# A change to a kernel

A Trainium2 kernel in raw Bass. Each change is traced through the code before it is run; then its result is given, and at the end why.

## The inputs

From the reference program:

~~~python
D_MODEL = 1024
BATCH = 1
SEQ = 256
DEPTH = 2
N_MIXERS = 3
Q_BLOCK = 128
ROPE_THETA = 500000.0
EPS = 1e-6
MAX_POS_OFFSET = 4096
SB_HEADS = 8
SB_HEAD_DIM = D_MODEL // SB_HEADS
MLA_HEADS = 8
MLA_Q_LORA = 256
MLA_KV_LORA = 128
MLA_NOPE_DIM = 128
MLA_ROPE_DIM = 64
MLA_V_DIM = D_MODEL // MLA_HEADS
DSA_HEADS = 8
DSA_KV_HEADS = 2
DSA_HEAD_DIM = 128
DSA_ROT_DIM = DSA_HEAD_DIM // 4
IDX_HEADS = 8
IDX_DIM = 64
IDX_ROT_DIM = IDX_DIM // 4
DSA_TOPK_MAX = 256
DSA_IN_WIDTH = (DSA_HEADS * DSA_HEAD_DIM + 2 * DSA_KV_HEADS * DSA_HEAD_DIM
                + IDX_HEADS * IDX_DIM + IDX_DIM + IDX_HEADS)
D_FF = 2816
N_EXPERTS = 8
TOP_K = 2
D_FF_EXPERT = 1408
kernel_name = 'hybrid_sb_mla_dsa_moe_adaln'
_drawn_inputs = setup_inputs
def setup_inputs(seed: int = 0) -> dict:
    key = jax.random.key(seed)
    keys = iter(jax.random.split(key, 40))
    def nrm(shape, scale):
        return jax.random.normal(next(keys), shape, jnp.float32) * scale
    def gain(shape):
        return 1.0 + nrm(shape, 0.02)
    d = D_MODEL
    n_a, n_b, n_c = _n_layers_of(N_MIXERS, 0), _n_layers_of(N_MIXERS, 1), _n_layers_of(N_MIXERS, 2)
    n_dense, n_moe = _n_layers_of(2, 0), _n_layers_of(2, 1)
    x = nrm((BATCH, SEQ, d), 1.0)
    c = nrm((BATCH, d), 1.0)
    offset = jax.random.randint(next(keys), (BATCH, 1), 0, MAX_POS_OFFSET, dtype=jnp.int32)
    positions = offset + jnp.arange(SEQ, dtype=jnp.int32)[None, :]
    return {
        'x': x,
        'c': c,
        'positions': positions,
        'ada_w': nrm((DEPTH, d, 6 * d), 0.5 * d ** -0.5),
        'ada_b': nrm((DEPTH, 6 * d), 0.02),
        'norm_g': gain((DEPTH, 4, d)),
        'sb_w_in': nrm((n_a, d, 3 * SB_HEADS * SB_HEAD_DIM), d ** -0.5),
        'sb_w_out': nrm((n_a, SB_HEADS * SB_HEAD_DIM, d), (SB_HEADS * SB_HEAD_DIM) ** -0.5),
        'mla_w_in': nrm((n_b, d, MLA_Q_LORA + MLA_KV_LORA + MLA_ROPE_DIM), d ** -0.5),
        'mla_g_q': gain((n_b, MLA_Q_LORA)),
        'mla_w_q_up': nrm((n_b, MLA_Q_LORA, MLA_HEADS * (MLA_NOPE_DIM + MLA_ROPE_DIM)), MLA_Q_LORA ** -0.5),
        'mla_g_kv': gain((n_b, MLA_KV_LORA)),
        'mla_w_kv_up': nrm((n_b, MLA_KV_LORA, MLA_HEADS * (MLA_NOPE_DIM + MLA_V_DIM)), MLA_KV_LORA ** -0.5),
        'mla_w_out': nrm((n_b, MLA_HEADS * MLA_V_DIM, d), (MLA_HEADS * MLA_V_DIM) ** -0.5),
        'dsa_w_in': nrm((n_c, d, DSA_IN_WIDTH), d ** -0.5),
        'dsa_g_kidx': gain((n_c, IDX_DIM)),
        'dsa_w_out': nrm((n_c, DSA_HEADS * DSA_HEAD_DIM, d), (DSA_HEADS * DSA_HEAD_DIM) ** -0.5),
        'ffn_w_gu': nrm((n_dense, d, 2 * D_FF), d ** -0.5),
        'ffn_w_down': nrm((n_dense, D_FF, d), D_FF ** -0.5),
        'moe_w_router': nrm((n_moe, d, N_EXPERTS), d ** -0.5),
        'moe_b_router': nrm((n_moe, N_EXPERTS), 0.01),
        'moe_w_gu': nrm((n_moe, N_EXPERTS, d, 2 * D_FF_EXPERT), d ** -0.5),
        'moe_w_down': nrm((n_moe, N_EXPERTS, D_FF_EXPERT, d), D_FF_EXPERT ** -0.5),
    }
def setup_inputs(seed=0):
    import zlib
    import numpy as np
    out = dict(_drawn_inputs(seed))
    spreads = {}
    factors = {'mla_g_q': 5.632, 'mla_g_kv': 3.383, 'moe_b_router': 3.139}
    for name, (base, spread) in spreads.items():
        noise = np.random.default_rng([zlib.crc32(name.encode()), seed]).standard_normal(out[name].shape)
        drawn = base * np.exp(spread * noise) if base else spread * noise
        out[name] = __import__('jax').numpy.asarray(drawn.astype(out[name].dtype))
    for name, factor in factors.items():
        out[name] = (out[name] * factor).astype(out[name].dtype)
    return out
~~~

## The kernel

This version passes the check below. Parts that the changes do not touch are left out, as marked.

~~~python
from contextlib import ExitStack
import concourse.bass as bass
from concourse import mybir
F32 = mybir.dt.float32
F32R = mybir.dt.float32r
I32 = mybir.dt.int32
ALU = mybir.AluOpType
ACT = mybir.ActivationFunctionType
AX = mybir.AxisListType
P = 128
T = 256
TC = T // P
D = 1024
DC = D // P
# ... lines 15 to 20 left out
QL, KVL, NOPE, ROPE = 256, 128, 128, 64
HR = ROPE // 2
MLA_IN = QL + KVL + ROPE
QW = NOPE + ROPE
KVW = 2 * P
E = 8
# ... lines 27 to 35 left out
NEG = -1.0e30
# ... lines 37 to 42 left out
NROWS = 21
def trunk(nc, x_d, c_d, pos_d, ada_w, ada_b, norm_g, sb_w_in, sb_w_out, mla_w_in, mla_g_q, mla_w_q_up,
# ... lines 45 to 108 left out
    with ctx:
        cursor = [(nc.sbuf_base + 63) // 32 * 32]
        def sb(name, shape, dt=F32, at=None):
            if at is None:
                at = cursor[0]
                cursor[0] += (4 * piece_elems(shape[1:]) + 31) // 32 * 32
            return nc.alloc_sbuf_tensor_at(name, shape, dt, offset=at)
# ... lines 116 to 120 left out
        xhat = sb("xhat", [P, TC, D])
        hT_at = cursor[0]
        hT_hi = sb("hT_hi", [P, DC, T], F32R)
        hT_lo = sb("hT_lo", [P, DC, T], F32R)
        gate = [sb(f"gate{w}", [P, D]) for w in range(2)]
        rows = sb("rows", [NROWS, D])
        ident = sb("ident", [P, P])
        ones = sb("ones", [P, P])
        neg_ge = sb("neg_ge", [P, P])
        neg_one = sb("neg_one", [P, P])
        before = sb("before", [P, P])
        causal = sb("causal", [P, P])
        cols = sb("cols", [P, DC, NROWS])
        lat_rows = sb("lat_rows", [3, P])
        lat_g = sb("lat_g", [P, 3])
        cond = sb("cond", [P, DC])
        shift = sb("shift", [P, 4, DC])
        scale = sb("scale", [P, 4, DC])
# ... lines 139 to 141 left out
        freq = sb("freq", [1, HR])
        pos_i = sb("pos_i", [P, TC], I32)
        pos_f = sb("pos_f", [P, TC])
        ang = sb("ang", [P, 2, TC, HR])
# ... lines 146 to 166 stand in the diff
        chosen = sb("chosen", [P, 2, TC, E])
        row_f = sb("row_f", [P, 2, TC])
        blank = sb("blank", [P, D])
        row_in = sb("row_in", [P, 2 * TC], I32)
        row_out = sb("row_out", [P, 2 * TC], I32)
        count_f = sb("count_f", [P, 1])
        n_last = sb("n_last", [P, 1], I32)
        acc_at = cursor[0]
        acc = sb("acc", [P, 6 * D])
        base = cursor[0]
        t32 = sb("t32", [P, DC, T], at=base + 36864)
        junk = sb("junk", [P, D], at=base)
        v0 = sb("v0", [P, TC, D], at=base)
        qkT = sb("qkT", [P, SB_H, 2 * T], at=base + 8192)
        stick = [sb(f"stick{g}", [P, 4, 3, P], at=base + 24576 + 6144 * g) for g in range(2)]
        gT_hi = sb("gT_hi", [P, FC, T], F32R, at=base)
        gT_lo = sb("gT_lo", [P, FC, T], F32R, at=base + 22528)
        hid = [sb(f"hid{b}", [P, 2, T], at=xhat_at + 2048 * b) for b in range(2)]
        qn = sb("qn", [P, TC, MLA_H * QW], at=base)
        kvn = sb("kvn", [P, TC, MLA_H * KVW], at=base + 12288)
        lat = sb("lat", [P, TC, QL + KVL], at=base + 28672)
        kr = sb("kr", [P, TC, ROPE], at=base + 31744)
        cT = sb("cT", [P, 3, T], at=base + 32256)
        cT_hi = sb("cT_hi", [P, 3, T], F32R, at=base + 35328)
        cT_lo = sb("cT_lo", [P, 3, T], F32R, at=base + 38400)
        krT = sb("krT", [ROPE, T], at=base + 41472)
        rt = sb("rt", [P, 4, MLA_H, HR], at=xhat_at)
        prob0 = sb("prob0", [P, 4, 3, P], at=base + 35328)
        prob1 = sb("prob1", [P, 4, 3, P], at=base + 28672)
        prob = [prob0, prob1]
        qnT = sb("qnT", [P, MLA_H, T], at=hT_at)
        knT = sb("knT", [P, MLA_H, T], at=hT_at + 8192)
        qrT = sb("qrT", [ROPE, MLA_H, T], at=acc_at)
        nmax = sb("nmax", [P, 2, TC, 4], at=base + 42496)
        psum_p = sb("psum_p", [P, 2, TC, 4], at=base + 42560)
        rsum = sb("rsum", [P, 2, TC, 4], at=base + 42624)
        xe_in = sb("xe_in", [P, D], at=base)
        ysb = sb("ysb", [P, D], at=base + 4096)
        xe32 = sb("xe32", [P, DC, P], at=base + 8192)
        xe_hi = sb("xe_hi", [P, DC, P], F32R, at=base + 12288)
        xe_lo = sb("xe_lo", [P, DC, P], F32R, at=base + 16384)
        eT_hi = sb("eT_hi", [P, EFC, P], F32R, at=base + 20480)
# ... lines 209 to 215 stand in the diff
        NB = 3
        m_hi = w_hi + [sb("m_hi2", [P, PIECE], F32R, at=acc_at + 8192)]
        m_lo = w_lo + [sb("m_lo2", [P, PIECE], F32R, at=acc_at + 16384)]
        x_rows = nc.dram_tensor("x_rows", [(VISITS + 1) * P, D], F32, kind="Internal").ap()
        y_rows = nc.dram_tensor("y_rows", [(VISITS + 1) * P, D], F32, kind="Internal").ap()
        assert base + 45056 <= nc.sbuf_usable_end, (base, nc.sbuf_usable_end)
        ps = ctx.enter_context(nc.psum_tensor("ps", [P, 8, 512], F32))
        def sem(name):
            return ctx.enter_context(nc.semaphore(name))
        landed = [sem(f"landed{r}") for r in range(R)]
        s_x, s_rows, s_small, s_out = sem("s_x"), sem("s_rows"), sem("s_small"), sem("s_out")
# ... lines 227 to 229 left out
        consts, idn = sem("consts"), sem("idn")
# ... lines 231 to 236 left out
        mod_mm, mod_ok = sem("mod_mm"), sem("mod_ok")
# ... lines 238 to 241 left out
        xhat_done = sem("xhat_done")
        tr_done = sem("tr_done")
        t_done, hThi, hTlo = sem("t_done"), sem("hThi"), sem("hTlo")
# ... lines 245 to 252 left out
        lat_ok, lat_T, cT_ok, cThi, cTlo = sem("lat_ok"), sem("lat_T"), sem("cT_ok"), sem("cThi"), sem("cTlo")
        ev_q, ev_kv, rope_ok = sem("ev_q"), sem("ev_kv"), sem("rope_ok")
        qT_mm, qT_ok, kT_mm, kT_ok = sem("qT_mm"), sem("qT_ok"), sem("kT_mm"), sem("kT_ok")
# ... lines 256 to 267 stand in the diff
                                              sem("e_glo"))
        e_y, e_blank = sem("e_y"), sem("e_blank")
        filled, total = [], [0] * R
# ... lines 271 to 285 left out
        def chain(eng, step_sem):
            count = [0]
            def link(ins):
                ins.then_inc(step_sem, 1)
                count[0] += 1
                eng.wait_ge(step_sem, count[0])
            return link
        block = ctx.enter_context(nc.Block())
        @block.sync
        def _(sp):
# ... lines 296 to 302 left out
            sp.wait_ge(consts, 7)
            for rows_d in (x_rows, y_rows):
                sp.dma_start(rows_d.rearrange("(p v) n -> p v n", p=P),
                             blank[:, :].unsqueeze(1).broadcast_to([P, VISITS + 1, D])).then_inc(s_blank, 16)
# ... lines 307 to 318 left out
        def _(pool):
            pool.memset(ones[:, :], 1.0).then_inc(consts, 1)
            pool.memset(neg_one[:, :], -1.0).then_inc(consts, 1)
            pool.memset(blank[:, :], 0.0).then_inc(consts, 1)
            pool.memset(causal[:, :], 0.0).then_inc(consts, 1)
# ... lines 324 to 331 stand in the diff
            pool.affine_select(out=neg_ge[:, :], in_=neg_one[:, :], compare_op=ALU.is_ge, fill=0.0, base=0,
                               pattern=[[-1, P]], channel_multiplier=1).then_inc(consts, 1)
            pool.affine_select(out=before[:, :], in_=ones[:, :], compare_op=ALU.is_gt, fill=0.0, base=0,
# ... lines 335 to 340 stand in the diff
                    for b in (0, 2):
                        pool.affine_select(out=stick[g][:, :, b, :], in_=stick[g][:, :, b, :], compare_op=ALU.is_gt,
                                           fill=0.0, base=0, pattern=[[0, 4], [1, P]], channel_multiplier=-1)\
# ... lines 344 to 346 left out
            for r in range(2):
                for c in range(TC):
                    n = TC * r + c
                    pool.indirect_dma_start(x_rows, bass.IndirectOffsetOnAxis(ap=row_in[:, n:n + 1], axis=0),
                                            xhat[:, c, :], None).then_inc(s_rows_x, 16)
# ... lines 352 to 374 left out
        def _(act):
            link = chain(act, act_step)
            act.dma_start(x[:, :, :], x_d[0].rearrange("(c p) n -> p c n", p=P)).then_inc(s_x, 16)
            act.dma_start(lat_rows[0:2, :], mla_g_q[0].rearrange("(k n) -> k n", n=P)).then_inc(s_lat, 16)
            act.dma_start(lat_rows[2:3, :], mla_g_kv).then_inc(s_lat, 16)
            act.dma_start(freq[:, :], inv_freq).then_inc(s_lat, 16)
# ... lines 381 to 388 stand in the diff
                if m >= 2:
                    act.wait_ge(used, m - 1)
                cols_n = piece_elems(stream[n][3])
                act.activation(w_hi[m % 2][:, 0:cols_n], ring[n % R][:, 0:cols_n], ACT.Copy).then_inc(hi_done, 1)
# ... lines 393 to 419 left out
            def modulated_hi(v):
                for b in range(4):
                    act.wait_ge(t_done, 4 * v + b + 1)
                    act.activation(hT_hi[:, 2 * b:2 * b + 2, :], t32[:, 2 * b:2 * b + 2, :], ACT.Copy)\
                        .then_inc(hThi, 1)
            def gain(n, w, b0):
                act.wait_ge(gate_mm, n + 1)
                act.activation(gate[w][:, :].rearrange("p (a b) -> p a b", a=2), ps[:, b0:b0 + 2, :],
                               ACT.Copy).then_inc(gain_ok, 1)
            def head_hi(g, n):
                act.wait_ge(pv_mm, n + 1)
                act.activation(hT_hi[:, 4 * g:4 * g + 4, :], ps[:, 4 * g:4 * g + 4, 0:T], ACT.Copy).then_inc(oT_hi, 1)
            act.wait_ge(consts, 1)
            warm(ACT.Silu)
            act.wait_ge(cols_ok, 1)
            act.activation(cond[:, :], cols[:, :, COND_ROW], ACT.Silu).then_inc(cond_ok, 1)
# ... lines 436 to 454 left out
            for g in range(6):
# ... lines 456 to 459 left out
                for b in range(2):
                    if g < 4:
                        s, h = g // 2, 4 * (g % 2) + 2 * b
                        act.activation(qkT[:, h:h + 2, s * T:(s + 1) * T],
                                       ps[:, 2 * g + b, :].rearrange("p (a t) -> p a t", a=2), ACT.Copy,
                                       scale=(float(P) ** -0.5 if s == 0 else 1.0)).then_inc(ev_qkv, 1)
# ... lines 466 to 491 left out
            def g_hi(j):
                act.wait_ge(hid_ok, j + 1)
                act.activation(gT_hi[:, 2 * j:2 * j + 2, :], hid[j % 2][:, :, :], ACT.Copy).then_inc(gThi, 1)
# ... lines 495 to 527 left out
            act.activation(cT_hi[:, :, :], cT[:, :, :], ACT.Copy).then_inc(cThi, 1)
            hi(M + 4)
            for u in range(2):
                act.wait_ge(used, M + 3 + u)
                for c in range(TC):
                    for s in range(2):
                        act.activation(qn[:, c, u * 768 + s * 384:u * 768 + (s + 1) * 384],
                                       ps[:, 4 * (1 - u) + 2 * c + s, 0:384], ACT.Copy,
                                       scale=float(QW) ** -0.5).then_inc(ev_q, 1)
            act.wait_ge(used, M + 5)
            for c in (1, 0):
                for s in range(4):
                    act.activation(kvn[:, c, s * 512:(s + 1) * 512], ps[:, 4 * c + s, :], ACT.Copy).then_inc(ev_kv, 1)
            act.wait_ge(qT_mm, 1)
            act.activation(qnT[:, :, :].rearrange("p (b a) t -> p b (a t)", b=4), ps[:, 4:8, :], ACT.Copy)\
                .then_inc(qT_ok, 1)
            act.wait_ge(rT_mm, 1)
            act.activation(qrT[:, :, :].rearrange("p (b a) t -> p b (a t)", b=4), ps[0:ROPE, 4:8, :], ACT.Copy)\
# ... lines 546 to 555 left out
                                   accum_out=psum_p[:, g, 1, h:h + 1]).then_inc(exp_ok, 1)
            for g in range(2):
                head_hi(g, 2 + g)
            for k in range(2, 4):
# ... lines 560 to 567 stand in the diff
                n_c = piece_elems(expert_piece(0, k % NK)[1])
                act.activation(m_hi[k % NB][:, 0:n_c], ring[(N0 + k) % R][:, 0:n_c], ACT.Copy).then_inc(hi_done, 1)
            ehi(0, 0)
            ehi(0, 1)
            warm(ACT.Exp)
            act.wait_ge(lg_mm, 1)
            act.wait_ge(wt_a, 1)
            act.activation(wt[:, 1, :], diff[:, :], ACT.Exp).then_inc(wt_ok, 1)
# ... lines 576 to 578 left out
            def x_half(n, b):
                act.wait_ge(e_xT, n + b + 1)
                for a in range(4):
                    k = 4 * b + a
                    ins = act.activation(xe32[:, k, :], ps[:, 1 + 2 * b, a * P:(a + 1) * P], ACT.Identity,
                                         scale=scale[:, 3, k:k + 1], bias=shift[:, 3, k:k + 1])
                ins.then_inc(e_t, 1)
                act.wait_ge(e_t, n + b + 1)
                act.activation(xe_hi[:, 4 * b:4 * b + 4, :], xe32[:, 4 * b:4 * b + 4, :], ACT.Copy).then_inc(e_xhi, 1)
            def y_out(n):
                act.wait_ge(used, n)
                act.activation(ysb[:, :].rearrange("p (a b) -> p a b", a=2), ps[:, 6:8, :], ACT.Copy).then_inc(e_y, 1)
# ... lines 591 to 595 left out
            def visit_hi(i, more):
# ... lines 597 to 601 left out
                def eg_hi(j):
                    act.wait_ge(e_hidT, EG * i + j + 1)
                    act.activation(eT_hi[:, f0[j]:f0[j] + EW[j], :].rearrange("p a b -> p (a b)"),
                                   ps[:, 2 * j, 0:gw[j]], ACT.Copy).then_inc(e_ghi, 1)
# ... lines 606 to 640 left out
        def _(dve):
            link = chain(dve, dve_step)
            pieces = [0]
            def lo(m):
# ... lines 645 to 649 left out
                dve.tensor_tensor(w_lo[m % 2][:, 0:cols_n], ring[n % R][:, 0:cols_n],
                                  w_hi[m % 2][:, 0:cols_n].bitcast(F32), ALU.subtract).then_inc(freed, 1)
            def ada(count):
                for _ in range(count):
# ... lines 654 to 659 left out
                    if k == 0:
                        dve.tensor_scalar(dst, ring[n % R][:, :], cond[:, 0:1], None, ALU.mult).then_inc(freed, 1)
                    else:
                        dve.wait_ge(freed, n)
                        dve.scalar_tensor_tensor(dst, ring[n % R][:, :], cond[:, k:k + 1], dst, ALU.mult,
                                                 ALU.add).then_inc(freed, 1)
            def mean_square(u, c, width):
                dve.wait_ge(ss_done, TC * u + c + 1)
                dve.tensor_scalar(ssq[:, u, c:c + 1], ssq[:, u, c:c + 1], 1.0 / width, EPS, ALU.mult, ALU.add)\
# ... lines 669 to 676 left out
            def normalise(u):
                if u == 0:
                    dve.wait_ge(s_x, 16)
                for c in range(TC):
                    rms(u, c, D)
                    dve.tensor_scalar(xhat[:, c, :], x[:, c, :], rstd[:, u, c:c + 1], None, ALU.mult)\
                        .then_inc(xhat_done, 1)
            def modulated(v, between=()):
                def cut(b):
                    dve.wait_ge(hThi, 4 * v + b + 1)
                    dve.tensor_tensor(hT_lo[:, 2 * b:2 * b + 2, :], t32[:, 2 * b:2 * b + 2, :],
                                      hT_hi[:, 2 * b:2 * b + 2, :].bitcast(F32), ALU.subtract).then_inc(hTlo, 1)
                for b in range(4):
                    dve.wait_ge(tr_done, 4 * v + b + 1)
                    for a in range(2):
                        k = 2 * b + a
                        ins = dve.tensor_scalar(t32[:, k, :], ps[:, b, a * T:(a + 1) * T], scale[:, v, k:k + 1],
                                                shift[:, v, k:k + 1], ALU.mult, ALU.add)
                    ins.then_inc(t_done, 1)
# ... lines 696 to 706 stand in the diff
            def gate_rows(n, w, b0):
                dve.wait_ge(gain_ok, n + 1)
                dve.wait_ge(gate_mm, n + 1)
                g = gate[w][:, :].rearrange("p (a b) -> p a b", a=2)
                dve.tensor_tensor(g, ps[:, b0:b0 + 2, :], g, ALU.mult).then_inc(gate_ok, 1)
            def residual(q, u, srcs, w):
                for c in range(TC):
                    rms(u, c, D)
                    dst, g = xhat[:, c, :], gate[w][:, :]
                    if len(srcs[c].shape) == 3:
                        dst, g = (a.rearrange("p (a b) -> p a b", a=2) for a in (dst, g))
                    link(dve.scalar_tensor_tensor(dst, srcs[c], rstd[:, u, c:c + 1], g, ALU.mult, ALU.mult))
                    dve.tensor_tensor(x[:, c, :], x[:, c, :], xhat[:, c, :], ALU.add).then_inc(x_done, 1)
                dve.wait_ge(x_done, TC * (q + 1))
            def head_lo(g, n):
                dve.wait_ge(oT_hi, n + 1)
                dve.tensor_tensor(hT_lo[:, 4 * g:4 * g + 4, :], ps[:, 4 * g:4 * g + 4, 0:T],
                                  hT_hi[:, 4 * g:4 * g + 4, :].bitcast(F32), ALU.subtract).then_inc(oT_lo, 1)
            dve.wait_ge(rowsT, 1)
            dve.tensor_copy(cols[:, :, :], ps[:, 5, 0:DC * NROWS].rearrange("p (k r) -> p k r", k=DC)).then_inc(cols_ok, 1)
# ... lines 727 to 729 left out
            ada(DC - 2)
            lo(0)
            mod_cols(0, 4)
            modulated(0)
# ... lines 734 to 739 left out
            dve.wait_ge(s_small, 48)
# ... lines 741 to 788 left out
            def g_lo(j):
                dve.wait_ge(gThi, j + 1)
                dve.tensor_tensor(gT_lo[:, 2 * j:2 * j + 2, :], hid[j % 2][:, :, :],
                                  gT_hi[:, 2 * j:2 * j + 2, :].bitcast(F32), ALU.subtract).then_inc(gTlo, 1)
            for j in range(FG):
# ... lines 794 to 800 left out
                dve.tensor_tensor(hid[j % 2][:, :, :], hid[j % 2][:, :, :],
                                  ps[:, 2 * (j % 2) + 1, :].rearrange("p (a t) -> p a t", a=2), ALU.mult)\
# ... lines 803 to 814 left out
            lo(M)
            residual(1, 3, [ps[:, 0:2, :], ps[:, 2:4, :]], 1)
            normalise(4)
# ... lines 818 to 823 stand in the diff
                for u, c, width in latents:
                    part(u, c, width)
            dve.wait_ge(rstd_done, TC * 7)
            for c in range(TC):
                dve.tensor_scalar(lat[:, c, 0:QL], ps[:, c, 0:QL], rstd[:, 5, c:c + 1], None, ALU.mult)
                dve.tensor_scalar(lat[:, c, QL:QL + KVL], ps[:, c, QL:QL + KVL], rstd[:, 6, c:c + 1], None, ALU.mult)
                ins = dve.tensor_copy(kr[:, c, :], ps[:, c, QL + KVL:MLA_IN])
            ins.then_inc(lat_ok, 1)
            gate_rows(2, 0, 4)
            lo(M + 3)
            dve.wait_ge(lat_T, 1)
            for k in range(3):
# ... lines 836 to 843 stand in the diff
            def rotate(x1, x2, cos, sin, t):
                dve.tensor_tensor(t[0], x1, cos, ALU.mult)
                dve.tensor_tensor(t[1], x2, sin, ALU.mult)
                dve.tensor_tensor(t[2], x2, cos, ALU.mult)
                link(dve.tensor_tensor(t[3], x1, sin, ALU.mult))
                dve.tensor_tensor(x1, t[0], t[1], ALU.subtract)
                return dve.tensor_tensor(x2, t[2], t[3], ALU.add)
            for c in range(TC):
                link(rotate(kr[:, c, 0:HR], kr[:, c, HR:ROPE], trig[:, 0, c, :], trig[:, 1, c, :],
                            [rt[:, n, 0, :] for n in range(4)]))
            dve.wait_ge(ev_q, 8)
            for c in range(TC):
                q = qn[:, c, :].rearrange("p (h w) -> p h w", h=MLA_H)
                cos, sin = (trig[:, s, c, :].unsqueeze(1).broadcast_to([P, MLA_H, HR]) for s in range(2))
                ins = rotate(q[:, :, NOPE:NOPE + HR], q[:, :, NOPE + HR:QW], cos, sin, [rt[:, n, :, :] for n in range(4)])
                if c + 1 < TC:
                    link(ins)
# ... lines 861 to 864 left out
            dve.tensor_copy(krT[:, :], ps[0:ROPE, 0, 0:T]).then_inc(rT_d, 1)
# ... lines 866 to 868 left out
            for g in range(2):
# ... lines 870 to 872 left out
                link(dve.tensor_tensor(prob[g][:, :, 0, :], sc[:, :, 0, :],
                                       causal[:, :].unsqueeze(1).broadcast_to([P, 4, P]), ALU.add))
                link(dve.tensor_tensor(prob[g][:, :, 2, :], sc[:, :, 2, :],
                                       causal[:, :].unsqueeze(1).broadcast_to([P, 4, P]), ALU.add))
                dve.tensor_reduce(nmax[:, g, 0, :], prob[g][:, :, 0, :], AX.X, ALU.max, negate=True)
                dve.tensor_reduce(nmax[:, g, 1, :], prob[g][:, :, 1:3, :].rearrange("p h b n -> p h (b n)"), AX.X,
                                  ALU.max, negate=True).then_inc(smax_ok, 1)
            for g in range(2):
                dve.wait_ge(exp_ok, 8 * (g + 1))
                link(dve.reciprocal(rsum[:, g, :, :], psum_p[:, g, :, :]))
                dve.tensor_tensor(prob[g][:, :, 0, :], prob[g][:, :, 0, :],
                                  rsum[:, g, 0, :].unsqueeze(2).broadcast_to([P, 4, P]), ALU.mult)
                late = prob[g][:, :, 1:3, :].rearrange("p h b n -> p h (b n)")
                dve.tensor_tensor(late, late, rsum[:, g, 1, :].unsqueeze(2).broadcast_to([P, 4, 2 * P]),
                                  ALU.mult).then_inc(prob_ok, 1)
# ... lines 888 to 891 left out
            for g in range(2):
                head_lo(g, 2 + g)
            lo(M + 2)
# ... lines 895 to 904 stand in the diff
                dve.tensor_tensor(m_lo[k % NB][:, 0:n_c], ring[(N0 + k) % R][:, 0:n_c],
# ... lines 906 to 944 stand in the diff
            link(dve.tensor_scalar(wt[:, 0, :], wt[:, 1, :], 1.0, None, ALU.add))
            link(dve.reciprocal(wt[:, 0, :], wt[:, 0, :]))
            link(dve.tensor_tensor(wt[:, 1, :], wt[:, 1, :], wt[:, 0, :], ALU.mult))
            def x_lo(n, b):
                dve.wait_ge(e_xhi, n + b + 1)
                dve.tensor_tensor(xe_lo[:, 4 * b:4 * b + 4, :], xe32[:, 4 * b:4 * b + 4, :],
                                  xe_hi[:, 4 * b:4 * b + 4, :].bitcast(F32), ALU.subtract).then_inc(e_xlo, 1)
# ... lines 952 to 958 left out
            def visit_lo(i, more):
                def times_up(j):
                    dve.wait_ge(e_sil, EG * i + j + 1)
                    dve.tensor_tensor(ehid[j % 2][:, 0:gw[j]], esil[j % 2][:, 0:gw[j]], ps[:, 2 * j + 1, 0:gw[j]],
                                      ALU.mult).then_inc(e_hid, 1)
                def eg_lo(j):
# ... lines 965 to 967 left out
                    dve.tensor_tensor(out, ps[:, 2 * j, 0:gw[j]], hi, ALU.subtract).then_inc(e_glo, 1)
# ... lines 969 to 990 left out
            for c in range(TC):
                dve.wait_ge(s_yof, 64)
                link(dve.tensor_scalar(macc[:, c, :], y_of[:, 0, c, :], wt[:, 0, c:c + 1], None, ALU.mult))
                dve.scalar_tensor_tensor(macc[:, c, :], y_of[:, 1, c, :], wt[:, 1, c:c + 1], macc[:, c, :], ALU.mult,
                                         ALU.add).then_inc(comb_ok, 1)
# ... lines 996 to 999 left out
        def _(pe):
# ... lines 1001 to 1020 left out
            def product_T(m, k0, b0, begin, end):
# ... lines 1022 to 1024 left out
                for f in range(4):
                    o = ps[:, b0 + f // 2, (f % 2) * T:(f % 2 + 1) * T]
                    for k in range(4):
                        w_h, w_l = bh[:, k, f * P:(f + 1) * P], bl[:, k, f * P:(f + 1) * P]
                        pe.matmul(o, w_h, hT_lo[:, k0 + k, :], start=(begin and k == 0 and f % 2 == 0), stop=False,
                                  skip_group_check=True)
                        pe.matmul(o, w_h, hT_hi[:, k0 + k, :], start=False, stop=False, skip_group_check=True)
                        ins = pe.matmul(o, w_l, hT_hi[:, k0 + k, :], start=False,
                                        stop=(end and k == 3 and f % 2 == 1), skip_group_check=True)
                ins.then_inc(used, 1)
            def transpose_xhat(v):
                for c in range(TC):
                    pe.wait_ge(xhat_done, TC * v + c + 1)
                    for b in range(4):
                        for a in range(2):
                            k = 2 * b + a
                            ins = pe.transpose(ps[:, b, a * T + c * P:a * T + (c + 1) * P],
# ... lines 1042 to 1052 stand in the diff
            def gate_spread(l, w, b0):
                s = 3 * w + 2
                for a in range(2):
                    pe.matmul(ps[:, b0 + a, :], ones[:, :], acc[:, s * D + a * 512:s * D + (a + 1) * 512],
                              start=True, stop=False)
                    pe.matmul(ps[:, b0 + a, :], ident[0:NROWS, 6 * l + s:6 * l + s + 1].to_broadcast([NROWS, P]),
                              rows[0:NROWS, a * 512:(a + 1) * 512], start=False, stop=True)
                for a in range(2):
                    r = 12 + 4 * l + 2 * w + 1
                    ins = pe.matmul(ps[:, b0 + 2 + a, :], ident[0:NROWS, r:r + 1].to_broadcast([NROWS, P]),
                                    rows[0:NROWS, a * 512:(a + 1) * 512], start=True, stop=True)
                ins.then_inc(gate_mm, 1)
            def ada_ready(l, thirds):
                pe.wait_ge(freed, ada_no[(l, thirds, DC - 1)] + 1)
            def bank(base_, step):
                return lambda c: ps[:, base_ + step * c, :]
            pe.wait_ge(idn, 1)
            pe.wait_ge(consts, 10)
            pe.wait_ge(s_rows, 16 * 3)
            for k in range(DC):
                ins = pe.transpose(ps[:, 5, k * NROWS:(k + 1) * NROWS], rows[0:NROWS, k * P:(k + 1) * P],
                                   ident[0:NROWS, 0:NROWS])
            ins.then_inc(rowsT, 1)
            transpose_xhat(0)
            def keep_clock(n):
                for _ in range(n):
                    pe.matmul(ps[:, 7, 0:P], ones[:, :], ones[:, :], start=True, stop=True)
            for k in range(3, DC):
# ... lines 1081 to 1085 left out
            for g in range(4):
                for h in range(2):
                    if g == 0:
                        pe.wait_ge(hTlo, 2 * h + 2)
                    if g == 2:
                        pe.wait_ge(mod_ok, 1)
                    product_T(2 * g + h, 4 * h, 2 * g, h == 0, h == 1)
                if g == 0:
                    pe.wait_ge(s_lat, 48)
                    pe.matmul(ps[:, 6, 0:HR], ones[0:1, :], freq[0:1, :], start=True, stop=True)
                    pe.transpose(ps[:, 6, HR:HR + 3], lat_rows[0:3, :], ident[0:3, 0:3]).then_inc(freqT, 1)
# ... lines 1097 to 1139 left out
            product(M + 1, 4, [(0, 512, bank(5, 2))], hT_hi, hT_lo, True, False)
# ... lines 1141 to 1143 left out
            product(M + 2, 0, [(0, 512, bank(4, 2))], hT_hi, hT_lo, False, True)
            ada_ready(0, 1)
            gate_spread(0, 0, 0)
            product(M + 3, 0, [(0, 512, bank(5, 2))], hT_hi, hT_lo, False, True, True)
            ada_ready(0, 2)
            pe.wait_ge(gate_ok, 1)
            mod_columns(1, 0)
            pe.wait_ge(mod_ok, 2)
# ... lines 1152 to 1154 left out
            for j in range(FG):
                if j >= 2:
                    pe.wait_ge(hid_ok, j - 1)
                for h in range(2):
                    if j == 0:
                        pe.wait_ge(hTlo, 6 + 2 * h)
# ... lines 1161 to 1163 left out
            halves = [(0, 512, bank(0, 2)), (512, 512, bank(1, 2))]
            for d in range(FG):
                pe.wait_ge(gTlo, d + 1)
                product(M + d, 2 * d, halves, gT_hi, gT_lo, d == 0, d == FG - 1, d == FG - 1)
# ... lines 1168 to 1179 stand in the diff
                for c in range(TC):
# ... lines 1181 to 1189 stand in the diff
            n = no_of[M + 4]
            pe.wait_ge(freed, n + 1)
            for c in range(TC):
                for s in range(4):
# ... lines 1194 to 1198 left out
            for h in range(MLA_H):
                for c in range(TC):
                    ins = pe.transpose(ps[:, 4 + h // 2, (h % 2) * T + c * P:(h % 2) * T + (c + 1) * P],
                                       qn[:, c, h * QW:h * QW + NOPE], ident[:, :])
            ins.then_inc(qT_mm, 1)
            pe.wait_ge(ev_kv, 8)
            for h in range(MLA_H):
                for c in range(TC):
                    ins = pe.transpose(ps[:, h // 2, (h % 2) * T + c * P:(h % 2) * T + (c + 1) * P],
                                       kvn[:, c, h * KVW:h * KVW + NOPE], ident[:, :])
# ... lines 1209 to 1211 left out
            for h in range(MLA_H):
                for c in range(TC):
                    ins = pe.transpose(ps[0:ROPE, 4 + h // 2, (h % 2) * T + c * P:(h % 2) * T + (c + 1) * P],
                                       qn[:, c, h * QW + NOPE:(h + 1) * QW], ident[:, :])
            ins.then_inc(rT_mm, 1)
            pe.wait_ge(kT_ok, 1)
            for c in range(TC):
                ins = pe.transpose(ps[0:ROPE, 0, c * P:(c + 1) * P], kr[:, c, :], ident[:, :])
# ... lines 1220 to 1222 left out
            for g in range(2):
                for h in range(4 * g, 4 * g + 4):
                    for q0, o, keys in ((0, ps[:, h, 0:P], P), (P, ps[:, h, P:3 * P], T)):
# ... lines 1226 to 1228 left out
            for g in range(2):
                pe.wait_ge(prob_ok, g + 1)
                for h in range(4):
                    for b in range(3):
                        ins = pe.transpose(ps[:, 4 * g + h, b * P:(b + 1) * P], prob[g][:, h, b, :], ident[:, :])
# ... lines 1234 to 1236 left out
                weighted_values(g, prob, lambda c, h: kvn[:, c, h * KVW + NOPE:(h + 1) * KVW])
            pe.wait_ge(oT_lo, 4)
            M = first["mla_out"]
# ... lines 1240 to 1268 stand in the diff
            def turn_x(n, b):
                for a in range(4):
                    k = 4 * b + a
                    ins = pe.transpose(ps[:, 1 + 2 * b, a * P:(a + 1) * P], xe_in[:, k * P:(k + 1) * P], ident[:, :])
# ... lines 1273 to 1383 left out
~~~

## The check

Each version is built for the chip and then run in the instruction-level simulator with its race detector on. The run must end, and the outputs must be finite and agree with the reference within bounds. A version can fail by a data race, a semaphore race, a deadlock, NaN or inf, wrong values, a read of memory that it has not written, or a refusal by the build. The simulator fills memory that was never written with NaN and refuses most reads of bytes that still belong to an earlier tile.

## Change 1, to the kernel above

~~~diff
--- before.py
+++ after.py
@@ -146,21 +146,21 @@
         turns = sb("turns", [P, 2, TC, HR])
         trig = sb("trig", [P, 2, TC, HR])
         wr = sb("wr", [P, DC, E])
-        wr_hi = sb("wr_hi", [P, DC, E], F32R)
-        wr_lo = sb("wr_lo", [P, DC, E], F32R)
-        br = sb("br", [E, 1])
+        wr_mod = sb("wr_mod", [P, DC, E])
+        br = sb("br", [1, E])
+        lg_add = sb("lg_add", [P, E])
+        ones_r = sb("ones_r", [P, P], F32R)
+        before_r = sb("before_r", [P, P], F32R)
         lg = sb("lg", [P, TC, E])
-        top8 = sb("top8", [P, TC, 8])
-        eq = sb("eq", [P, TC, E])
-        eight = sb("eight", [P, E])
-        kmax = sb("kmax", [P, TC, 8])
-        one1 = sb("one1", [P, TC, E])
-        one2 = sb("one2", [P, TC, E])
-        lg2 = sb("lg2", [P, TC, E])
-        top8b = sb("top8b", [P, TC, 8])
+        earlier = sb("earlier", [P, E, E])
+        above = sb("above", [P, TC, E, E])
+        level = sb("level", [P, TC, E, E])
+        rank = sb("rank", [P, TC, E])
+        one = sb("one", [P, 2, TC, E])
+        gap = sb("gap", [P, TC, E])
         diff = sb("diff", [P, TC])
         wt = sb("wt", [P, 2, TC])
-        member = sb("member", [P, TC, E])
+        member = sb("member", [P, TC, E], F32R)
         row_of = sb("row_of", [P, E])
         over = sb("over", [P, TC, E])
         place = sb("place", [P, TC, E])
@@ -209,7 +209,7 @@
         eT_lo = sb("eT_lo", [P, EFC, P], F32R, at=base + 26112)
         esil = [sb(f"esil{b}", [P, 512], at=base + 31744 + 2048 * b) for b in range(2)]
         ehid = [sb(f"ehid{b}", [P, 512], at=base + 35840 + 2048 * b) for b in range(2)]
-        lgT = sb("lgT", [E, T], at=acc_at + 2048)
+        xT32 = sb("xT32", [P, TC, DC, P], at=base + 36864)
         mjunk = sb("mjunk", [P, D], at=acc_at + 4096)
         y_of = sb("y_of", [P, 2, TC, D], at=hT_at)
         macc = sb("macc", [P, TC, D], at=base)
@@ -256,12 +256,13 @@
         rT_mm, rT_a, rT_d = sem("rT_mm"), sem("rT_a"), sem("rT_d")
         s_mm, smax_ok, exp_ok, prob_ok, pT_mm, pT_ok = (sem("s_mm"), sem("smax_ok"), sem("exp_ok"),
                                                         sem("prob_ok"), sem("pT_mm"), sem("pT_ok"))
+        xr_mm, xr_a, xr_d, bias_mm, bias_ok, mod_r = (sem("xr_mm"), sem("xr_a"), sem("xr_d"), sem("bias_mm"),
+                                                      sem("bias_ok"), sem("mod_r"))
         lg_mm, wt_a, wt_ok, member_ok, pos_mm, visit_ok = (sem("lg_mm"), sem("wt_a"), sem("wt_ok"),
                                                            sem("member_ok"), sem("pos_mm"), sem("visit_ok"))
         row_ok, s_rows_x, s_xe, comb_ok = sem("row_ok"), sem("s_rows_x"), sem("s_xe"), sem("comb_ok")
         s_blank = sem("s_blank")
         s_y, s_ylast, s_yof = sem("s_y"), sem("s_ylast"), sem("s_yof")
-        wr_cut, lgT_mm, lgT_ok = sem("wr_cut"), sem("lgT_mm"), sem("lgT_ok")
         dve_step, act_step = sem("dve_step"), sem("act_step")
         e_xT, e_t, e_xhi, e_xlo = sem("e_xT"), sem("e_t"), sem("e_xhi"), sem("e_xlo")
         e_sil, e_hid, e_hidT, e_ghi, e_glo = (sem("e_sil"), sem("e_hid"), sem("e_hidT"), sem("e_ghi"),
@@ -324,8 +325,7 @@
             pool.memset(ident[:, :], 0.0).then_inc(consts, 1)
             pool.iota(row_of[:, :], pattern=[[P, E]], base=0, channel_multiplier=0,
                       allow_small_or_imprecise_dtypes=True).then_inc(consts, 1)
-            pool.iota(eight[:, :], pattern=[[-1, E]], base=E, channel_multiplier=0,
-                      allow_small_or_imprecise_dtypes=True).then_inc(consts, 1)
+            pool.memset(earlier[:, :, :], 1.0).then_inc(consts, 1)
             pool.wait_ge(consts, 7)
             pool.affine_select(out=ident[:, :], in_=ident[:, :], compare_op=ALU.not_equal, fill=1.0, base=0,
                                pattern=[[-1, P]], channel_multiplier=1).then_inc(idn, 1)
@@ -335,6 +335,8 @@
                                pattern=[[1, P]], channel_multiplier=-1).then_inc(consts, 1)
             pool.affine_select(out=causal[:, :], in_=causal[:, :], compare_op=ALU.is_ge, fill=NEG, base=0,
                                pattern=[[-1, P]], channel_multiplier=1).then_inc(consts, 1)
+            pool.affine_select(out=earlier[:, :, :], in_=earlier[:, :, :], compare_op=ALU.is_gt, fill=0.0, base=0,
+                               pattern=[[1, E], [-1, E]], channel_multiplier=0).then_inc(consts, 1)
             for n, g in enumerate((1, 0)):
                 for ready, masked in ((sp_ok, sp_masked), (a_ok, a_masked)):
                     pool.wait_ge(ready, n + 1)
@@ -381,8 +383,7 @@
             act.dma_start(pos_i[:, :], pos_d[0].rearrange("(c p) -> p c", p=P),
                           allow_slow_non_contiguous=True).then_inc(s_small, 16)
             act.dma_start(wr[:, :, :], w_router[0].rearrange("(k p) n -> p k n", p=P)).then_inc(s_small, 16)
-            act.dma_start(br[:, :], b_router.rearrange("o e -> e o"), allow_slow_non_contiguous=True)\
-                .then_inc(s_small, 16)
+            act.dma_start(br[:, :], b_router).then_inc(s_small, 16)
             def hi(m):
                 n = no_of[m]
                 wait_piece(act, n)
@@ -560,8 +561,10 @@
                 hi(M + k)
             warm(ACT.Sqrt)
             branch_squares(8, 7, 0, M + 3, mjunk)
-            modulated_hi(3)
-            act.activation(wr_hi[:, :, :], wr[:, :, :], ACT.Copy).then_inc(wr_cut, 1)
+            for c in range(TC):
+                act.wait_ge(xr_mm, 2 * c + 1)
+                act.activation(xT32[:, c, 0:4, :].rearrange("p k n -> p (k n)"), ps[:, 2 * c, :], ACT.Copy)\
+                    .then_inc(xr_a, 1)
             def ehi(i, k):
                 wait_expert_piece(act, i, k)
                 act.wait_ge(used, M0 + max(k - NB + 1, 0) + NK * i)
@@ -696,11 +699,11 @@
                     if b:
                         cut(b - 1)
                 cut(3)
-            def mod_cols(v, b):
+            def mod_cols(v, b, at=0):
                 l, w = divmod(v, 2)
                 dve.wait_ge(mod_mm, v + 1)
-                dve.tensor_tensor(shift[:, v, :], ps[:, b, 0:DC], cols[:, :, 6 * l + 3 * w], ALU.add)
-                link(dve.tensor_tensor(scale[:, v, :], ps[:, b, DC:2 * DC], cols[:, :, 6 * l + 3 * w + 1], ALU.add))
+                dve.tensor_tensor(shift[:, v, :], ps[:, b, at:at + DC], cols[:, :, 6 * l + 3 * w], ALU.add)
+                link(dve.tensor_tensor(scale[:, v, :], ps[:, b, at + DC:at + 2 * DC], cols[:, :, 6 * l + 3 * w + 1], ALU.add))
                 dve.scalar_tensor_tensor(scale[:, v, :], scale[:, v, :], 1.0, cols[:, :, 12 + 4 * l + 2 * w],
                                          ALU.add, ALU.mult).then_inc(mod_ok, 1)
                 dve.wait_ge(mod_ok, v + 1)
@@ -818,6 +821,7 @@
             mod_cols(2, 4)
             modulated(2)
             lo(M + 1)
+            mod_cols(3, 5)
             lo(M + 2)
             latents = [(u, c, width) for u, width in ((5, QL), (6, KVL)) for c in range(TC)]
             for part in (mean_square, inverse_root):
@@ -836,8 +840,14 @@
                 ins = dve.tensor_scalar(cT[:, k, :], ps[:, 2 + k // 2, (k % 2) * T:(k % 2 + 1) * T], lat_g[:, k:k + 1],
                                         None, ALU.mult)
             ins.then_inc(cT_ok, 1)
+            dve.tensor_tensor(wr_mod[:, :, :], wr[:, :, :], scale[:, 3, :].unsqueeze(2).broadcast_to([P, DC, E]), ALU.mult)\
+                .then_inc(mod_r, 1)
             dve.wait_ge(cThi, 1)
             dve.tensor_tensor(cT_lo[:, :, :], cT[:, :, :], cT_hi[:, :, :].bitcast(F32), ALU.subtract).then_inc(cTlo, 1)
+            dve.wait_ge(bias_mm, 1)
+            dve.tensor_copy(lg_add[:, :], ps[:, 0, MLA_IN:MLA_IN + E]).then_inc(bias_ok, 1)
+            dve.tensor_copy(ones_r[:, :], ones[:, :])
+            dve.tensor_copy(before_r[:, :], before[:, :]).then_inc(mod_r, 1)
             lo(M + 4)
             dve.wait_ge(trig_ok, 1)
             dve.wait_ge(lat_ok, 1)
@@ -895,10 +905,9 @@
             lo(M + 3)
             residual(2, 7, [ps[:, 0:2, :], ps[:, 2:4, :]], 0)
             normalise(8)
-            mod_cols(3, 4)
-            modulated(3)
-            dve.wait_ge(wr_cut, 1)
-            dve.tensor_tensor(wr_lo[:, :, :], wr[:, :, :], wr_hi[:, :, :].bitcast(F32), ALU.subtract).then_inc(wr_cut, 1)
+            for c in range(TC):
+                dve.wait_ge(xr_mm, 2 * c + 2)
+                dve.tensor_copy(xT32[:, c, 4:8, :].rearrange("p k n -> p (k n)"), ps[:, 2 * c + 1, :]).then_inc(xr_d, 1)
             def elo(i, k):
                 dve.wait_ge(hi_done, M0 + k + 1 + NK * i)
                 n_c = piece_elems(expert_piece(0, k % NK)[1])
@@ -906,39 +915,40 @@
                                   m_hi[k % NB][:, 0:n_c].bitcast(F32), ALU.subtract).then_inc(freed, 1)
             elo(0, 0)
             elo(0, 1)
-            dve.wait_ge(lgT_mm, 1)
-            dve.tensor_scalar(lgT[:, :], ps[0:E, 2, 0:T], br[:, 0:1], None, ALU.add).then_inc(lgT_ok, 1)
             dve.wait_ge(lg_mm, 1)
-            link(dve.tensor_copy(lg[:, :, :], ps[:, 2, 0:TC * E].rearrange("p (c e) -> p c e", c=TC)))
-            def best(logits, top, one):
-                def both(step):
-                    step(0)
-                    link(step(1))
-                both(lambda c: dve.max(top[:, c, :], logits[:, c, :]))
-                both(lambda c: dve.scalar_tensor_tensor(eq[:, c, :], logits[:, c, :], top[:, c, 0:1], eight[:, :],
-                                                        ALU.is_equal, ALU.mult))
-                both(lambda c: dve.max(kmax[:, c, :], eq[:, c, :]))
-                both(lambda c: dve.tensor_scalar(one[:, c, :], eq[:, c, :], kmax[:, c, 0:1], None, ALU.is_equal))
-            best(lg, top8, one1)
-            link(dve.scalar_tensor_tensor(lg2[:, :, :].rearrange("p c e -> p (c e)"),
-                                          one1[:, :, :].rearrange("p c e -> p (c e)"), NEG,
-                                          lg[:, :, :].rearrange("p c e -> p (c e)"), ALU.mult, ALU.add))
-            best(lg2, top8b, one2)
-            dve.tensor_tensor(member[:, :, :], one1[:, :, :], one2[:, :, :], ALU.add).then_inc(member_ok, 1)
-            dve.tensor_tensor(diff[:, :], top8b[:, :, 0], top8[:, :, 0], ALU.subtract).then_inc(wt_a, 1)
+            dve.wait_ge(bias_ok, 1)
+            link(dve.tensor_tensor(lg[:, :, :], ps[:, 0, 0:TC * E].rearrange("p (c e) -> p c e", c=TC),
+                                   lg_add[:, :].unsqueeze(1).broadcast_to([P, TC, E]), ALU.add))
+            other = lg[:, :, :].unsqueeze(2).broadcast_to([P, TC, E, E])
+            own = lg[:, :, :].unsqueeze(3).broadcast_to([P, TC, E, E])
+            for c in range(TC):
+                dve.tensor_tensor(level[:, c, :, :], other[:, c, :, :], own[:, c, :, :], ALU.is_ge)
+            for c in range(TC):
+                ins = dve.tensor_tensor(above[:, c, :, :], other[:, c, :, :], own[:, c, :, :], ALU.is_gt)
+            link(ins)
+            link(dve.tensor_tensor(level[:, :, :, :], level[:, :, :, :],
+                                   earlier[:, :, :].unsqueeze(1).broadcast_to([P, TC, E, E]), ALU.mult))
+            link(dve.tensor_tensor(above[:, :, :, :], above[:, :, :, :], level[:, :, :, :], ALU.max))
+            link(dve.tensor_reduce(rank[:, :, :], above[:, :, :, :], AX.X, ALU.add))
+            dve.tensor_scalar(member[:, :, :], rank[:, :, :], 2.0, None, ALU.is_lt).then_inc(member_ok, 1)
+            for r in range(2):
+                ins = dve.tensor_scalar(one[:, r, :, :], rank[:, :, :], float(r), None, ALU.is_equal)
+            link(ins)
+            link(dve.tensor_tensor(gap[:, :, :], one[:, 1, :, :], one[:, 0, :, :], ALU.subtract))
+            link(dve.tensor_tensor(gap[:, :, :], gap[:, :, :], lg[:, :, :], ALU.mult))
+            dve.tensor_reduce(diff[:, :], gap[:, :, :], AX.X, ALU.add).then_inc(wt_a, 1)
             dve.wait_ge(pos_mm, 1)
-            dve.wait_ge(member_ok, 1)
-            where = ps[:, 2, 32:32 + TC * E].rearrange("p (c e) -> p c e", c=TC)
+            where = ps[:, 0, 32:32 + TC * E].rearrange("p (c e) -> p c e", c=TC)
             dve.tensor_scalar(over[:, :, :], where, float(CAP), float((E - 1) * CAP), ALU.is_ge, ALU.mult)
             link(dve.tensor_tensor(place[:, :, :], where, row_of[:, :].unsqueeze(1).broadcast_to([P, TC, E]), ALU.add))
             link(dve.tensor_tensor(place[:, :, :], place[:, :, :], over[:, :, :], ALU.add))
-            dve.tensor_tensor(chosen[:, 0, :, :], one1[:, :, :], place[:, :, :], ALU.mult)
-            link(dve.tensor_tensor(chosen[:, 1, :, :], one2[:, :, :], place[:, :, :], ALU.mult))
+            link(dve.tensor_tensor(chosen[:, :, :, :], one[:, :, :, :],
+                                   place[:, :, :].unsqueeze(1).broadcast_to([P, 2, TC, E]), ALU.mult))
             link(dve.tensor_reduce(row_f[:, :, :], chosen[:, :, :, :], AX.X, ALU.add))
             rows_flat = row_f[:, :, :].rearrange("p r c -> p (r c)")
             dve.tensor_copy(row_in[:, :], rows_flat).then_inc(row_ok, 1)
             dve.tensor_scalar(row_out[:, :], rows_flat, float(P), None, ALU.add).then_inc(row_ok, 1)
-            link(dve.tensor_reduce(count_f[:, :], ps[:, 2, 48:48 + E], AX.X, ALU.max))
+            link(dve.tensor_reduce(count_f[:, :], ps[:, 0, 48:48 + E], AX.X, ALU.max))
             link(dve.tensor_scalar(count_f[:, :], count_f[:, :], float(CAP), float(E), ALU.is_gt, ALU.mult))
             dve.tensor_scalar(n_last[:, :], count_f[:, :], float(E - 1), None, ALU.add).then_inc(visit_ok, 1)
             dve.wait_ge(wt_ok, 1)
@@ -1042,11 +1052,11 @@
                                                xhat[:, c, k * P:(k + 1) * P], ident[:, :])
                         if c + 1 == TC:
                             ins.then_inc(tr_done, 1)
-            def mod_columns(v, b):
+            def mod_columns(v, b, at=0):
                 l, w = divmod(v, 2)
                 for s in range(2):
                     for k in range(DC):
-                        ins = pe.matmul(ps[:, b, s * DC + k:s * DC + k + 1],
+                        ins = pe.matmul(ps[:, b, at + s * DC + k:at + s * DC + k + 1],
                                         acc[:, (3 * w + s) * D + k * P:(3 * w + s) * D + (k + 1) * P],
                                         ones[:, 0:1], start=True, stop=True)
                 ins.then_inc(mod_mm, 1)
@@ -1168,12 +1178,13 @@
             ada_ready(1, 2)
             pe.wait_ge(gate_ok, 2)
             mod_columns(2, 4)
+            mod_columns(3, 5)
             transpose_xhat(2)
             M = first["mla_in"]
             for h in range(2):
                 pe.wait_ge(hTlo, 10 + 2 * h)
                 product(M + h, 4 * h, [(0, MLA_IN, lambda c: ps[:, c, 0:MLA_IN])], hT_hi, hT_lo, h == 0, h == 1)
-            pe.wait_ge(mod_ok, 3)
+            pe.wait_ge(mod_ok, 4)
             gate_spread(1, 0, 4)
             pe.wait_ge(lat_ok, 1)
             for k in range(3):
@@ -1181,9 +1192,16 @@
                     ins = pe.transpose(ps[:, 2 + k // 2, (k % 2) * T + c * P:(k % 2) * T + (c + 1) * P],
                                        lat[:, c, k * P:(k + 1) * P], ident[:, :])
             ins.then_inc(lat_T, 1)
+            pe.wait_ge(s_small, 48)
+            for k in range(DC):
+                pe.matmul(ps[:, 0, MLA_IN:MLA_IN + E], shift[:, 3, k:k + 1].to_broadcast([P, P]), wr[:, k, :],
+                          start=(k == 0), stop=False)
+            pe.matmul(ps[:, 0, MLA_IN:MLA_IN + E], ones[0:1, :], br[0:1, :], start=False, stop=True).then_inc(bias_mm, 1)
             pe.wait_ge(cTlo, 1)
             pe.wait_ge(gate_ok, 3)
             for u in range(2):
+                if u == 1:
+                    pe.wait_ge(bias_ok, 1)
                 product(M + 2 + u, 0, [(s * 384, 384, lambda c, s=s, u=u: ps[:, 4 * (1 - u) + 2 * c + s, 0:384])
                                        for s in range(2)], cT_hi, cT_lo, True, True)
             pe.wait_ge(ev_q, 8)
@@ -1240,29 +1258,30 @@
             for g in range(2):
                 for h in range(2):
                     product(M + 2 * g + h, 4 * h, [(0, 512, bank(g, 2))], hT_hi, hT_lo, h == 0, h == 1, g + h == 2)
-            mod_columns(3, 4)
-            transpose_xhat(3)
-            pe.wait_ge(hTlo, 16)
-            pe.wait_ge(wr_cut, 2)
-            for k in range(DC):
-                for a in (wr_lo, wr_hi):
-                    for b in (hT_lo, hT_hi):
-                        ins = pe.matmul(ps[0:E, 2, 0:T], a[:, k, :], b[:, k, :],
-                                        start=(k == 0 and a is wr_lo and b is hT_lo),
-                                        stop=(k == DC - 1 and a is wr_hi and b is hT_hi))
-            ins.then_inc(lgT_mm, 1)
-            pe.wait_ge(lgT_ok, 1)
-            for c in range(TC):
-                ins = pe.transpose(ps[:, 2, c * E:(c + 1) * E], lgT[:, c * P:(c + 1) * P], ident[0:E, 0:E])
+            for c in range(TC):
+                pe.wait_ge(xhat_done, TC * 3 + c + 1)
+                for b in range(2):
+                    for a in range(4):
+                        k = 4 * b + a
+                        ins = pe.transpose(ps[:, 2 * c + b, a * P:(a + 1) * P], xhat[:, c, k * P:(k + 1) * P], ident[:, :])
+                    ins.then_inc(xr_mm, 1)
+            pe.wait_ge(mod_r, 2)
+            for c in range(TC):
+                pe.wait_ge(xr_a, c + 1)
+                for k in range(DC):
+                    if k == 4:
+                        pe.wait_ge(xr_d, c + 1)
+                    ins = pe.matmul(ps[:, 0, c * E:(c + 1) * E], xT32[:, c, k, :], wr_mod[:, k, :],
+                                    start=(k == 0), stop=(k == DC - 1))
             ins.then_inc(lg_mm, 1)
             pe.wait_ge(member_ok, 1)
             for c in range(TC):
-                o = ps[:, 2, 32 + c * E:32 + (c + 1) * E]
+                o = ps[:, 0, 32 + c * E:32 + (c + 1) * E]
                 if c:
-                    pe.matmul(o, ones[:, :], member[:, 0, :], start=True, stop=False)
-                pe.matmul(o, before[:, :], member[:, c, :], start=(c == 0), stop=True)
-            for c in range(TC):
-                ins = pe.matmul(ps[:, 2, 48:48 + E], ones[:, :], member[:, c, :], start=(c == 0), stop=(c == TC - 1))
+                    pe.matmul(o, ones_r[:, :], member[:, 0, :], start=True, stop=False)
+                pe.matmul(o, before_r[:, :], member[:, c, :], start=(c == 0), stop=True)
+            for c in range(TC):
+                ins = pe.matmul(ps[:, 0, 48:48 + E], ones_r[:, :], member[:, c, :], start=(c == 0), stop=(c == TC - 1))
             ins.then_inc(pos_mm, 1)
             pe.wait_ge(mod_ok, 4)
             gate_spread(1, 1, 4)
~~~

### Trace

1. Hunks in diff order.
 - Allocations: `wr_hi`/`wr_lo` and the top8/eq family go. `wr_mod`, `br [1,E]`, `lg_add`, `ones_r`, `before_r`, `earlier`, `above`, `level`, `rank`, `one` and `gap` come, and `member` becomes F32R.
 - `lgT` goes; `xT32` comes at base+36864.
 - Semaphores: `xr_mm`, `xr_a`, `xr_d`, `bias_mm`, `bias_ok`, `mod_r` in; `wr_cut`, `lgT_mm`, `lgT_ok` out.
 - Pool: the `eight` iota becomes a memset of `earlier`, plus a later affine_select on `consts`.
 - ACT: the `br` DMA changes; `modulated_hi(3)` becomes two copies into `xT32`.
 - DVE: `mod_cols` gains `at`, `mod_cols(3, 5)` moves earlier; `wr_mod`, `lg_add` and F32R copies are added; ranking is rewritten; PSUM reads move from bank 2 to bank 0.
 - PE: `mod_columns(3, 5)` moves earlier, a bias group goes to bank 0 columns 448:456, and transposes, logits and positions use banks 0 to 3.

2. Space. Growth is 1856 bytes per partition: 256+32+32+512+512+256+512+512+64+128+64 added beside the removed 512+32+480. The total cannot be formed because ring lines are left out. `xT32` takes 2·8·128·4 = 8192 bytes, ending at base+45056, exactly the asserted extent.

3. `consts`. The initial seven increments remain seven, with the memset in place of the iota. Then come `neg_ge` 8, `before` 9, `causal` 10, `earlier` 11. PE's wait of 10 still covers `before` and `ones`. Does anything order DVE's read of `earlier` after increment 11? DVE has no printed wait on 11. The affine_select stands before the stick loop on Pool, whose masks feed layer 0 attention, and those consumers lie far upstream of routing. Its in-place input is closed by `pool.wait_ge(consts, 7)`. The Trainium skill's GPSIMD page warns that consecutive Pool instructions are not a barrier between cores; here each core rewrites its own partitions, and a later mask's completion needs every core to have passed the earlier instruction.

4. Early modulation columns. PE runs `mod_columns(2, 4)` then `mod_columns(3, 5)`. v=3 reads acc columns 3D to 5D; `ada_ready(1, 2)` waits for the last third. Bank 5: could an earlier reader be alive? `pe.wait_ge(gate_ok, 2)` follows DVE's gate evacuation, which waited for `gain_ok`; the FFN products use banks 0 to 3. DVE reads bank 4 while PE writes bank 5, so they are different banks. DVE's `mod_cols(3, 5)` waits `mod_mm` 4, which PE supplies without needing it. PE then waits `mod_ok` 4 before `gate_spread(1, 0, 4)` reuses bank 5. DVE's preceding `lo(M + 1)` feeds the product that PE needs, so no cycle forms.

5. Bias. PE has passed `lat_ok` 1, issued after the DVE reads of banks 0 and 1, themselves after the ACT squares through `rstd_done`. PE waits `s_small` 48: pos, `wr` and `br`, three DMAs of 16. The eight matmuls broadcast a shift column as stationary, K=128, M=128, N=8; the ninth adds `ones[0:1]` by `br[0:1]`. Columns 448 to 455 fit in 512, and start is only at k=0. DVE reads bank 0 after `bias_mm`; PE meanwhile writes banks 4 to 7 for u=0, and u=1 returns to banks 0 to 3 only after `bias_ok` 1. PE's bias waits for nothing DVE does after `cT_ok`, so DVE's wait cannot close a loop.

6. `wr_mod`: DVE has waited `s_small` 48 earlier and `mod_ok` 4 inside `mod_cols`. `mod_r` reaches 1 there and 2 after `before_r`; `ones_r` is between them on the same in-order engine. PE waits 2. DVE reads `ones` and `before` after `bias_mm`, which PE sent after its own `consts` 10.

7. Transposes. PE waits `xhat_done` 7 then 8, as the removed block did. Increments: c=0 gives 1 for bank 0 and 2 for bank 1; c=1 gives 3 for bank 2 and 4 for bank 3. ACT waits 1 and 3 and reads banks 0 and 2; DVE waits 2 and 4 and reads banks 1 and 3. The banks' older contents were read by the residual before `xhat_done` 7. `xT32` overlays `prob0`, `krT`, `nmax` and `rsum`; their PE readers precede the transposes in PE order, and their DVE and ACT uses precede the attention output.

8. Logits. For c=0 PE waits `xr_a` 1 before writing bank 0, which only ACT had read, and `xr_d` 1 before k=4. For c=1 the values are 2 and 2. The c=1 start clears bank 0's written bits after the c=0 group is complete, so no partial sum is lost. `ehid` at base+35840 to 39936 overlaps `xT32`; DVE writes it only after `lg_mm`.

9. Arithmetic. Old logits were (xhat·scale+shift)·wr+br. New ones are xhat·(scale·wr) plus the shift product and br, equal and in plain fp32. `earlier[a,b]` is 1 for a>b; `other` carries lg[b] and `own` lg[a]. With equal logits at 2 and 5, expert 5 counts 2, and expert 2 does not count 5. Ranks are a permutation of 0 to 7, so `member` selects exactly two, and `diff` = second minus first, as before.

10. DVE hazards. The `level` writes precede the `above` writes and `link` waits on the last; each dependent step is linked. `lg` waits `bias_ok`. Operands have at most three free dimensions; the scalar-operands page of the Trainium skill gives `s3s3d3_tt` three 3-D patterns, which fits if the partition is separate. `member`, `ones_r` and `before_r` are F32R, written by VectorE and used in pairs; zeros and ones are exact.

11. Positions now use bank 0, columns 32:48 and 48:56. PE writes after `member_ok`, when DVE's logit read has completed. DVE reads after `pos_mm`. Could an expert product hit bank 0 (`ps[:, 2 * j, ...]`, j=0) during the `count_f` read? `turn_x` uses banks 1 and 3. The gate product needs `xe_lo`, and `x_lo` is issued by DVE after the `count_f` read. The PE wait lines are left out. Gate spreading uses banks 4 to 7.

12. Removed waits: `hTlo` 16 and `wr_cut` go with the products that needed them. No printed line still waits on their counts or on `tr_done` for v=3.

13. Weighing: every new access has an ordering line except DVE's read of `earlier` (step 3) and the left-out visit waits. The riskiest is the reuse of bank 0 for bias and logits, closed by `bias_ok` and `xr_a`. The printed lines point to a version that should complete with the right values.

Verdict before the run: it passes the check (chance of passing: 82 in 100).

### Result

The version passed the check.

## Why change 1 passed

A near version failed with a data race:

~~~text
PsumBankConflict: PSUM bank conflict (core 0): DVE READ(ps) and the earlier PE WRITE(ps) both use PSUM bank 4, partitions 0-31, and nothing orders them: the earlier instruction is PE instruction #2123 and engine DVE is only synchronized with PE instructions through #2107.
Prior Instruction I-4745 :  PE Matmult out=[dt.float32@ps_set+2079:[[4096, 128], [1, 1]]] in=[dt.float32@ones_67_set:[[128, 128], [1, 1]], dt.float32@acc_113_set+4992:[[6144, 128], [1, 128]]] start_tensor_calc=True stop_tensor_calc=True tile_size=(128, 128) tile_position=(0, 0)  update:S[mod_mm]++1
[cut]
~~~

From that version to this one:

~~~diff
--- before.py
+++ after.py
@@ -822,5 +822,5 @@
             modulated(2)
             lo(M + 1)
-            mod_cols(3, 4, 2 * DC)
+            mod_cols(3, 5)
             lo(M + 2)
             latents = [(u, c, width) for u, width in ((5, QL), (6, KVL)) for c in range(TC)]
@@ -1179,5 +1179,5 @@
             pe.wait_ge(gate_ok, 2)
             mod_columns(2, 4)
-            mod_columns(3, 4, 2 * DC)
+            mod_columns(3, 5)
             transpose_xhat(2)
             M = first["mla_in"]
~~~

The easiest place to break was the pair `mod_columns(2, 4)` and `mod_columns(3, 5)`, which PE issues with no wait between them. `mod_mm` 3 releases DVE's `mod_cols(2, 4)` to read bank 4 while PE is still issuing the second set. Bank 5 keeps that set clear of DVE's read.

The near version wrote it with `mod_columns(3, 4, 2 * DC)`. The message fits:
- `ps+2079` is 4·512+31, so bank 4, column 31.
- `acc+4992` is 4·1024+7·128, the s=1, k=7 matmul of v=3.
- DVE was synchronized through #2107, which is 16 instructions before #2123, exactly one set.

Disjoint columns did not help. The rule is one bank and quadrant, not one address; both the message and the Trainium skill's PSUM page state it.

Between `mod_columns(3, 5)` and `gate_spread(1, 0, 4)`, the only printed read of bank 5 is in `mod_cols(3, 5)`, after `mod_mm` 4. `pe.wait_ge(mod_ok, 4)` comes before `gate_spread(1, 0, 4)` reuses banks 4 and 5. In the kernel before the change, `mod_columns(3, 4)` stood much later in PE's order, after a `mod_ok` 3 wait.

The bias columns in bank 0 are closed by `bias_mm` and `bias_ok`; the logits there are closed by `xr_a`.

The trace in hindsight. Step 4 decided it: "DVE reads bank 4 while PE writes bank 5, so they are different banks", with `mod_ok` 4 before reuse. Step 13 ranks bank 0 as riskiest, while the near version's run shows the bank 4/5 split to be the delicate spot. Step 3 (stick masks ordering `earlier`), step 4 (earlier users of bank 5) and step 11 (visit waits) rest partly on left-out lines. The pass settles those three orderings, the unformed space total of step 2, and the operand shapes of step 10 for the build and simulator only; nothing was run on a chip.

To carry over. When a change places a second PE result next to one that another engine is released to read, compare PSUM banks rather than columns, and look for a wait between the first result's semaphore increment and the second write.
